# A change to a kernel

A Trainium2 kernel in raw Bass. Each change is traced through the code before it is run; then its result is given, and at the end why.

## The inputs

From the reference program:

~~~python
D_MODEL = 1024
BATCH = 1
SEQ = 512
DEPTH = 2
N_MIXERS = 2
N_NSA_LAYERS = (DEPTH + 1) // 2
N_DIFF_LAYERS = DEPTH // 2
EPS = 1e-6
ROPE_THETA = 500000.0
ROT_FRACTION_DIV = 4
D_FF = 4 * D_MODEL
NEG_INF = -1e30
BIG = 1e9
NSA_HEAD_DIM = 64
NSA_HEADS = D_MODEL // NSA_HEAD_DIM
NSA_KV_GROUPS = 4
NSA_HPG = NSA_HEADS // NSA_KV_GROUPS
CMP_BLOCK = 32
CMP_STRIDE = 16
CMP_HIDDEN = 4 * NSA_HEAD_DIM
SLC_BLOCK = 64
SLC_TOPK = 16
WINDOW = 512
NSA_Q_BLOCK = 32
NSA_KV_WIDTH = NSA_KV_GROUPS * NSA_HEAD_DIM
NSA_IN_SPLITS = [NSA_HEADS * NSA_HEAD_DIM] + [NSA_KV_WIDTH] * 6 + [NSA_HEADS * 3]
NSA_IN_WIDTH = sum(NSA_IN_SPLITS)
DIFF_HEAD_DIM = 64
DIFF_HEADS = D_MODEL // (2 * DIFF_HEAD_DIM)
DIFF_IN_WIDTH = 3 * D_MODEL
ATTN_Q_BLOCK = 128
kernel_name = "hybrid_nsa_diffattn_sqrelu"
_drawn_inputs = setup_inputs
def setup_inputs(seed: int = 0) -> dict:
    key = jax.random.key(seed)
    ks = list(jax.random.split(key, 24))
    nrm = lambda k, shape, s: jax.random.normal(k, shape, jnp.float32) * s
    LA, LB, hd = N_NSA_LAYERS, N_DIFF_LAYERS, NSA_HEAD_DIM
    return {
        "x": nrm(ks[0], (BATCH, SEQ, D_MODEL), 1.0),
        "attn_norm_g": 1.0 + nrm(ks[1], (DEPTH, D_MODEL), 0.02),
        "mlp_norm_g": 1.0 + nrm(ks[2], (DEPTH, D_MODEL), 0.02),
        "nsa_w_in": nrm(ks[3], (LA, D_MODEL, NSA_IN_WIDTH), D_MODEL ** -0.5),
        "nsa_ck_pos": nrm(ks[4], (LA, CMP_BLOCK, hd), 0.1),
        "nsa_ck_w1": nrm(ks[5], (LA, CMP_BLOCK * hd, CMP_HIDDEN), (CMP_BLOCK * hd) ** -0.5),
        "nsa_ck_w2": nrm(ks[6], (LA, CMP_HIDDEN, hd), CMP_HIDDEN ** -0.5),
        "nsa_cv_pos": nrm(ks[7], (LA, CMP_BLOCK, hd), 0.1),
        "nsa_cv_w1": nrm(ks[8], (LA, CMP_BLOCK * hd, CMP_HIDDEN), (CMP_BLOCK * hd) ** -0.5),
        "nsa_cv_w2": nrm(ks[9], (LA, CMP_HIDDEN, hd), CMP_HIDDEN ** -0.5),
        "nsa_w_out": nrm(ks[10], (LA, D_MODEL, D_MODEL), D_MODEL ** -0.5),
        "diff_w_in": nrm(ks[11], (LB, D_MODEL, DIFF_IN_WIDTH), D_MODEL ** -0.5),
        "diff_lq1": nrm(ks[12], (LB, DIFF_HEAD_DIM), 0.1),
        "diff_lk1": nrm(ks[13], (LB, DIFF_HEAD_DIM), 0.1),
        "diff_lq2": nrm(ks[14], (LB, DIFF_HEAD_DIM), 0.1),
        "diff_lk2": nrm(ks[15], (LB, DIFF_HEAD_DIM), 0.1),
        "diff_subln_g": 1.0 + nrm(ks[16], (LB, 2 * DIFF_HEAD_DIM), 0.02),
        "diff_w_out": nrm(ks[17], (LB, D_MODEL, D_MODEL), D_MODEL ** -0.5),
        "mlp_w_up": nrm(ks[18], (DEPTH, D_MODEL, D_FF), D_MODEL ** -0.5),
        "mlp_w_down": nrm(ks[19], (DEPTH, D_FF, D_MODEL), D_FF ** -0.5),
        "final_norm_g": 1.0 + nrm(ks[20], (D_MODEL,), 0.02),
    }
def setup_inputs(seed=0):
    import zlib
    import numpy as np
    out = dict(_drawn_inputs(seed))
    spreads = {}
    factors = {'attn_norm_g': 4.751,
     'nsa_ck_pos': 8.0,
     'diff_lq1': 2.945,
     'diff_lq2': 200.0,
     'diff_lk2': 2.707,
     'diff_subln_g': 78.694,
     'final_norm_g': 25.757}
    for name, (base, spread) in spreads.items():
        noise = np.random.default_rng([zlib.crc32(name.encode()), seed]).standard_normal(out[name].shape)
        drawn = base * np.exp(spread * noise) if base else spread * noise
        out[name] = __import__('jax').numpy.asarray(drawn.astype(out[name].dtype))
    for name, factor in factors.items():
        out[name] = (out[name] * factor).astype(out[name].dtype)
    return out
~~~

## The kernel

This version passes the check below. Parts that the changes do not touch are left out, as marked.

~~~python
import math
from contextlib import ExitStack
import numpy as np
import concourse.bass as bass
from concourse import mybir
F32 = mybir.dt.float32
F32R = mybir.dt.float32r
BF16 = mybir.dt.bfloat16
ALU = mybir.AluOpType
ACT = mybir.ActivationFunctionType
X = mybir.AxisListType.X
P = 128
S = 512
D = 1024
T = S // P
KT = D // P
NB = 512
HD = 64
GROUPS = 4
HPG = 4
NC = 32
ROT = 16
# ... lines 23 to 25 left out
DH = 8
EPS = 1e-6
SCALE = HD ** -0.5
# ... lines 29 to 33 left out
C_ID, C_MASK, C_COS, C_SIN, C_CCOS, C_CSIN, C_CADD, C_CMUL, C_END = (
# ... lines 35 to 37 left out
B_MLP0, B_DIFF, B_OUT1, B_MLP1, B_ALL = 9, 25, 31, 33, 49
G_CMP, G_W1K, G_W1V, G_SLC, G_WIN, G_Q, G_GATE, G_OUT0 = 0, 4, 5, 6, 10, 14, 22, 26
G_MLP0, G_DIFF, G_OUT1, G_MLP1 = 34, 66, 90, 98
def build(nc, a, out):
    with ExitStack() as ctx:
        def sb(name, shape, dt=F32):
            return ctx.enter_context(nc.sbuf_tensor(name, shape, dt))
        def sem(name):
            return ctx.enter_context(nc.semaphore(name))
        x_res = sb("x_res", [P, T, D])
        act_hi = sb("act_hi", [P, KT, S], F32R)
        act_lo = sb("act_lo", [P, KT, S], F32R)
        w_raw = sb("w_raw", [P, 4, 1024])
        w_hi = sb("w_hi", [P, 2, 4096], F32R)
        w_lo = sb("w_lo", [P, 2, 4096], F32R)
        kst = sb("kst", [P, 2, 2, 2, S], F32R)
        ar_r = sb("ar_r", [P, 8192], F32R)
        ar_f = sb("ar_f", [P, 10240])
        o_buf = sb("o_buf", [P, S])
        rtmp = sb("rtmp", [P, 256])
        cst = sb("cst", [P, C_END])
        vec = sb("vec", [P, V_END])
        ident_b = sb("ident_b", [P, P], BF16)
        mask_b = sb("mask_b", [P, P], BF16)
        lam2 = sb("lam2", [P, 2])
        st = sb("st", [P, 96])
        ps = ctx.enter_context(nc.psum_tensor("ps", [P, 8, NB], F32))
        ident = cst[:, C_ID:C_ID + P]
# ... lines 66 to 70 left out
        y_buf = ar_f[:, 8192:9216]
        z_buf = ar_f[:, 9216:10240]
        x_cmp = ar_f[:, 8192:10240].rearrange("p (j c) -> p j c", j=16)
        q_raw = ar_f[:, 0:4096].rearrange("p (t c) -> p t c", t=T)
        k_raw = ar_f[:, 4096:6144].rearrange("p (b t c) -> p b t c", b=2, t=T)
        lamv_in = ar_f[:, 7168:7424]
        gate = ar_f[:, 7424:7616].rearrange("p (t c) -> p t c", t=T)
        gate_st = ar_f[:, 7616:7664].rearrange("p (t c) -> p t c", t=T)
# ... lines 79 to 85 stand in the diff
        tail_raw = ar_f[:, 0:384]
        w2_raw = ar_f[:, 384:640]
        relu_b = ar_f[:, 0:1024].rearrange("p (u c) -> p u c", u=2)
        sq_b = ar_f[:, 1024:2048].rearrange("p (u c) -> p u c", u=2)
# ... lines 90 to 96 stand in the diff
        v_st = ar_r[:, 4096:5120].rearrange("p (t b c) -> p t b c", t=T, b=2)
        kc = ar_r[:, 5120:5376].rearrange("p (z c) -> p z c", z=2)
        vc = ar_r[:, 5376:5504]
        vc_st = ar_r[:, 5504:5632]
        vc_rep = ar_r[:, 5632:6144].rearrange("p (g c) -> p g c", g=GROUPS)
        q_stack = ar_r[:, 6144:8192].rearrange("p (h q) -> p h q", h=HPG)
        k_stack = kst[:, 0]
# ... lines 104 to 108 left out
        a_lo = ar_r[:, 4096:8192].rearrange("p (f c) -> p f c", f=8)
        dv_all = ar_r[:, :].rearrange("p (t h c) -> p t h c", t=T, h=DH)
# ... lines 111 to 123 stand in the diff
        c_st = sb("c_st", [P, 4, 16])
        one = sb("one", [P, 1])
        nmax4, rsum4, rinv4 = st[:, 60:64], st[:, 64:68], st[:, 68:72]
        subg = sb("subg", [P, 1])
        x_landed = [sem(f"x_landed{t}") for t in range(T)]
        cst_landed, small_landed, gfin_landed = sem("cst_landed"), sem("small_landed"), sem("gfin_landed")
        part_landed = [sem(f"part_landed{j}") for j in range(4)]
        stored = [sem(f"stored{u}") for u in range(2)]
        hi_split, lo_split = sem("hi_split"), sem("lo_split")
        small_hi, small_lo = sem("small_hi"), sem("small_lo")
        tok_done, tok_free = sem("tok_done"), sem("tok_free")
# ... lines 135 to 142 left out
        cmp_ready = sem("cmp_ready")
        gate_tanh = sem("gate_tanh")
        lam_arg, lam_exp = sem("lam_arg"), sem("lam_exp")
        roped, gates_ready, gate_staged, stage_hi, stage_filled, st_turned, stacked_a, stacked_v = (
            sem(n) for n in ("roped", "gates_ready", "gate_staged", "stage_hi", "stage_filled", "st_turned",
                             "stacked_a", "stacked_v"))
        v_staged, cs_done, cs_sub, cs_exp, cs_coef, pc_ready, pc_turned, pc_hi, pc_lo = (
            sem(n) for n in ("v_staged", "cs_done", "cs_sub", "cs_exp", "cs_coef", "pc_ready", "pc_turned",
                             "pc_hi", "pc_lo"))
        cs_masked, cs_max, cs_sum, cs_inv = (sem(n) for n in ("cs_masked", "cs_max", "cs_sum", "cs_inv"))
# ... lines 153 to 166 stand in the diff
            def __init__(self, eng, s):
                self.eng, self.s, self.base, self.loop = eng, s, 0, 0
            def after(self, ins):
                ins.then_inc(self.s, 1)
                self.base += 1
                self.eng.wait_ge(self.s, self.loop + self.base)
            def enter(self, i, per):
                self.loop, self.at, self.per = i * per, self.base, per
            def leave(self, count):
                assert self.base == self.at + self.per, (self.base - self.at, self.per)
                self.base, self.loop = self.at + self.per * count, 0
        SLOT0 = -22
        UNITS = 2 * HPG * T
        L_MAX, L_EXP, L_NORM, L_TURN, L_SPLIT, L_PV = 1, 2, 3, 4, 5, 6
        TURNS = (-19, -17, -15, -13, -11, -9, -7, 0)
        def at(gg, per, n):
            g, off = gg
            assert isinstance(g, int) or off * per + n > 0, (off, per, n)
            return g * per + (off * per + n)
        def place(gg, per, n):
            return gg[0] * per + (gg[1] * per + n)
        def first(gg):
            return isinstance(gg[0], int) and sum(gg) == 0
# ... lines 190 to 204 stand in the diff
            if isinstance(par, int):
                return kst[:, par, z, br, 0:n]
# ... lines 207 to 212 stand in the diff
        def part_source(n, j):
            if n in (B_W1K, B_W1V):
# ... lines 215 to 234 left out
        def _(sp):
            for t in range(T):
                sp.dma_start(x_res[:, t, :], a["x"][P * t:P * (t + 1), :]).then_inc(x_landed[t], 16)
            def load(n, j, src):
                if not isinstance(n, int) or n > 0:
                    sp.wait_ge(lo_split, n * 4 + (j - 3))
                if len(src.shape) == 3 and src.shape[1] == 4:
                    dst = w_raw[:, j, :].rearrange("p (k c) -> p k c", k=4)
                else:
                    dst = w_raw[:, j, :].rearrange("p (k c) -> p k c", k=2)
# ... lines 245 to 265 left out
        def _(pool):
# ... lines 267 to 275 left out
            def hold(s, value):
                if not isinstance(value, int) or value > 0:
                    pool.wait_ge(s, value).then_inc(pool_passed, 1)
# ... lines 279 to 323 left out
            def slot(gg, k):
                if 0 <= k - L_NORM < UNITS:
                    norm_probs(gg, k - L_NORM)
                if k + 2 in TURNS:
                    fill(gg, TURNS.index(k + 2))
                if k == 3:
                    stage_values(gg, 0)
                if k == 7:
                    stage_values(gg, 1)
                if k == 10:
                    hold(cs_coef, at(gg, 1, 1))
                    ef = c_sc.rearrange("p (r n) -> p r n", n=NC)
                    pool.tensor_tensor(ef, ef, c_st[:, 3, :].unsqueeze(2).broadcast_to([P, 16, NC]),
# ... lines 337 to 355 stand in the diff
        def _(act):
            order = Order(act, act_order)
# ... lines 358 to 395 left out
            def split_next(n, j, wait):
                if j == 0:
                    act.wait_ge(*wait)
                split_hi(n, j)
# ... lines 400 to 441 left out
            def exps(gg, v):
# ... lines 443 to 445 left out
                act.activation(probs[:, v % 4, 0:n], ps[:, v % 4, 0:n], ACT.Exp, bias=nmax4[:, v % 4:v % 4 + 1],
                               accum_out=rsum4[:, v % 4:v % 4 + 1]).then_inc(exp_done, 1)
# ... lines 448 to 465 left out
            def slot(gg, k):
                if 0 <= k - L_SPLIT < UNITS:
                    turned_hi(gg, k - L_SPLIT)
                if 0 <= k - L_EXP < UNITS:
                    exps(gg, k - L_EXP)
                if k - 1 in TURNS and TURNS.index(k - 1) not in (1, 3):
                    stack(gg, TURNS.index(k - 1))
                if k == 8:
                    act.wait_ge(cs_sub, at(gg, 1, 1))
                    act.activation(c_sc, c_sc, ACT.Exp).then_inc(cs_exp, 1)
                if k == 12:
                    act.wait_ge(pc_turned, at(gg, 1, 1))
                    act.copy(pct[0], ps[:, 7, :]).then_inc(pc_hi, 1)
                if k >= 14 and (k - 14) % 8 == 0:
# ... lines 480 to 486 stand in the diff
                split_next(B_MLP0, j, (tok_done, G_OUT0 + 4))
            norm_tail(4, G_OUT0 + 4)
            def relu(u, u_abs):
# ... lines 490 to 494 left out
                act.activation(a_hi[:, u, :], relu_b[:, u % 2, :], ACT.Square).then_inc(a_hi_done, 1)
# ... lines 496 to 514 left out
            for b in range(6):
                prev = (tok_done, G_DIFF + 4 * b)
# ... lines 517 to 565 stand in the diff
            mlp_layer(B_MLP1, G_MLP1, 32, "end")
            for t in range(T):
                act.wait_ge(tok_free, G_MLP1 + 28 + t + 1)
                if t:
                    act.wait_ge(ss_done, 16 + t)
                act.activation(y_buf, x_res[:, t, :], ACT.Square, accum_out=ss[:, 16 + t:17 + t]).then_inc(ss_done, 1)
        @block.vector
        def _(dve):
            order = Order(dve, dve_order)
            def sub(out_, in0, hi):
                return dve.tensor_tensor(out_, in0, hi.bitcast(F32), ALU.subtract)
# ... lines 577 to 611 left out
            for m in range(4):
# ... lines 613 to 620 left out
                for gl in range(2):
                    r, g = HD * gl, 2 * (m % 2) + gl
                    src = ps[r:r + HD, bank, :].rearrange("p (n b) -> p b n", b=16)
                    for par in range(2):
                        for jh in range(2):
                            pos = vec[r:r + HD, V_POS + 32 * v + 16 * par + 8 * jh:V_POS + 32 * v + 16 * par + 8 * jh + 8]
                            ins = dve.tensor_tensor(
# ... lines 628 to 650 left out
            def rope_small(dst, src, cos, sin, tmp):
                h = ROT // 2
                dve.tensor_tensor(tmp[..., 0:h], src[..., h:ROT], sin[..., 0:h], ALU.mult)
                dve.tensor_tensor(dst, src[..., 0:ROT], cos, ALU.mult)
                order.after(dve.tensor_tensor(tmp[..., h:ROT], src[..., 0:h], sin[..., h:ROT], ALU.mult))
                return dve.tensor_tensor(dst, dst, tmp, ALU.add)
            def rope_out(dst, src, t, u):
                n, h = src.shape[1], ROT // 2
                cos = tab(C_COS + ROT * t, ROT).unsqueeze(1).broadcast_to([P, n, ROT])
                sin = tab(C_SIN + ROT * t, ROT).unsqueeze(1).broadcast_to([P, n, ROT])
                tmp = rtmp[:, 128 * u:128 * u + ROT * n].rearrange("p (n r) -> p n r", r=ROT)
                dve.tensor_tensor(tmp[:, :, 0:h], src[:, :, h:ROT], sin[:, :, 0:h], ALU.mult)
                dve.tensor_tensor(tmp[:, :, h:ROT], src[:, :, 0:h], sin[:, :, h:ROT], ALU.mult)
                dve.tensor_tensor(dst[:, :, 0:ROT], src[:, :, 0:ROT], cos, ALU.mult)
                ins = dve.tensor_copy(dst[:, :, ROT:], src[:, :, ROT:])
                return ins, lambda: dve.tensor_tensor(dst[:, :, 0:ROT], dst[:, :, 0:ROT], tmp, ALU.add)
# ... lines 667 to 750 left out
            def slot(gg, k):
# ... lines 752 to 773 left out
                if k == 7:
                    dve.wait_ge(cs_max, at(gg, 1, 1))
                    dve.tensor_tensor(er, er, c_st[:, 0, :].unsqueeze(2).broadcast_to([P, 16, NC]),
                                      ALU.subtract).then_inc(cs_sub, 1)
                if k == 9:
                    dve.wait_ge(cs_sum, at(gg, 1, 1))
                    dve.reciprocal(c_st[:, 2, :], c_st[:, 1, :]).then_inc(cs_inv, 1)
                if k - 1 in TURNS and TURNS.index(k - 1) in (1, 3):
                    stack(gg, TURNS.index(k - 1))
                if k == 12:
                    dve.wait_ge(pc_hi, at(gg, 1, 1))
                    sub(pct[1], ps[:, 7, :], pct[0]).then_inc(pc_lo, 1)
                if k >= 15 and (k - 15) % 8 == 0:
# ... lines 787 to 793 stand in the diff
                dve.tensor_tensor(xs, ps[:, bank, :], xs, ALU.add).then_inc(tok_free, 1)
            def norm_tail(q0):
# ... lines 796 to 829 left out
            for b in range(6):
                for t in range(T):
                    split_lo(B_DIFF + b + 1, t)
                    gr = G_DIFF + 4 * b + t
                    dve.wait_ge(tok_done, gr + 1)
# ... lines 835 to 915 stand in the diff
            dve.wait_ge(gfin_landed, 16)
            for t in range(T):
# ... lines 918 to 920 left out
                dve.scalar_tensor_tensor(out=fin[:, t % 2, :], in0=x_res[:, t, :], scalar=rstd[:, 16 + t:17 + t],
                                         in1=gfin, op0=ALU.mult, op1=ALU.mult).then_inc(z_done, 1)
        @block.tensor
        def _(pe):
            def mm(o, l, r, start, stop):
                return pe.matmul(o, l, r, start=start, stop=stop)
            def product(o, pairs, start=True, stop=True):
                for i, (l, r) in enumerate(pairs):
                    ins = mm(o, l, r, start and i == 0, stop and i == len(pairs) - 1)
                return ins
# ... lines 931 to 940 left out
            def token_group(gr, bank, sl, t, n=NB, w=None):
                wh = (lambda k: w_hi[:, sl, NB * k:NB * (k + 1)]) if w is None else (lambda k: w[:, 0, n * k:n * (k + 1)])
                wl = (lambda k: w_lo[:, sl, NB * k:NB * (k + 1)]) if w is None else (lambda k: w[:, 1, n * k:n * (k + 1)])
                pairs = []
# ... lines 945 to 1063 left out
            def slot(gg, k):
                if 0 <= k < UNITS:
                    scores(gg, k)
                if 0 <= k - L_TURN < UNITS:
                    turn(gg, k - L_TURN)
                v = k - L_PV
                if 0 <= v < UNITS and v % 4 == 3:
                    values(gg, v // 8, v // 4 % 2)
                if k in TURNS:
                    turn_stack(gg, TURNS.index(k))
                if 2 <= k < 6:
                    block_scores(gg, k - 2)
                if k == 11:
                    pe.wait_ge(pc_ready, at(gg, 1, 1))
# ... lines 1078 to 1084 stand in the diff
            for t in range(T):
                norm_turn(4 + t, t)
            pe.wait_ge(act_ready, 8)
            def mlp_step(n, gr, up):
                for c in range(4):
                    sl = (B_MLP0 + c) % 2
                    whole(n + c)
                    for j in range(4):
# ... lines 1093 to 1104 left out
                        pairs = []
# ... lines 1106 to 1113 left out
                        ins.then_inc(tok_done, 1)
# ... lines 1115 to 1119 left out
            mlp_layer(B_MLP0, G_MLP0, 0)
            for t in range(T):
# ... lines 1122 to 1174 stand in the diff
            for t in range(T):
                norm_turn(12 + t, t)
# ... lines 1177 to 1209 left out
        one = np.asarray(pos).reshape(16, 2, HD).transpose(2, 1, 0).reshape(HD, 32)
# ... lines 1211 to 1214 left out
    ins = {
        "x": np.asarray(x)[0], "consts": _constants(), "vectors": vectors,
        "w_in": np.asarray(nsa_w_in)[0], "ck_w1": np.asarray(nsa_ck_w1)[0], "ck_w2": np.asarray(nsa_ck_w2)[0],
        "cv_w1": np.asarray(nsa_cv_w1)[0], "cv_w2": np.asarray(nsa_cv_w2)[0], "w_out": np.asarray(nsa_w_out)[0],
        "diff_in": np.asarray(diff_w_in)[0], "diff_out": np.asarray(diff_w_out)[0],
        "w_up": np.asarray(mlp_w_up), "w_down": np.asarray(mlp_w_down),
# ... lines 1221 to 1223 left out
    ins = {n: np.ascontiguousarray(v) for n, v in ins.items()}
# ... lines 1225 to 1231 left out
~~~

## The check

Each version is built for the chip and then run in the instruction-level simulator with its race detector on. The run must end, and the outputs must be finite and agree with the reference within bounds. A version can fail by a data race, a semaphore race, a deadlock, NaN or inf, wrong values, a read of memory that it has not written, or a refusal by the build. The simulator fills memory that was never written with NaN and refuses most reads of bytes that still belong to an earlier tile. The race detector takes semaphore waits and drains, with what follows from them, as order. Queue order serves between TensorE's matmuls and transposes, except in the row-tile case below; on another engine it does not order a compute instruction's write after an earlier compute instruction's read, whatever the distance. It also counts as data races, when nothing orders them, two engines on one PSUM bank and 32-partition quadrant, reads included; two matmuls from different row tiles of one tiling mode into one bank and quadrant; and two Pool instructions in which different Q7 cores both read or both write the same 16 partitions, the cores being counted from each operand's start partition. A wait on an engine's compute instruction covers its earlier compute instructions. Most reads of SBUF or PSUM bytes last written under another tensor's name are refused, padding included.

## Change 1, to the kernel above

~~~diff
--- before.py
+++ after.py
@@ -79,7 +79,6 @@
         stage = ar_f[:, 6144:7168].rearrange("p (u t c) -> p u t c", u=2, t=T)
         c_sc = ar_f[:, 7680:8192]
         probs = ar_f[:, 8192:10240].rearrange("p (u k) -> p u k", u=4)
-        prob = ar_f[:, 8192:10240].rearrange("p (u b k) -> p u b k", u=2, b=2)
         g_h, g_a, g_b = (ar_f[:, 6144 + 256 * i:6400 + 256 * i] for i in range(3))
         kc_f = ar_f[:, 6912:6976]
         kc_r = ar_f[:, 6976:7040]
@@ -90,7 +89,6 @@
         gfin = ar_f[:, 2048:3072]
         fin = ar_f[:, 3072:5120].rearrange("p (u c) -> p u c", u=2)
         dk_raw = ar_f[:, 4096:8192].rearrange("p (t c) -> p t c", t=T)
-        d_st = ar_f[:, 9216:10240].rearrange("p (t z c d) -> p t z c d", t=T, z=2, c=2)
         xc_hi = [ar_r[:, 4096 * v:4096 * v + 2048].rearrange("p (j c) -> p j c", j=16) for v in range(2)]
         xc_lo = [ar_r[:, 4096 * v + 2048:4096 * v + 4096].rearrange("p (j c) -> p j c", j=16) for v in range(2)]
         v_all = ar_r[:, 0:4096].rearrange("p (t b g c) -> p t b g c", t=T, b=2, g=GROUPS)
@@ -111,13 +109,10 @@
         slot0 = [w_hi[:, 0, :], w_lo[:, 0, :]]
         pct = [s[:, 3328:3840] for s in slot0]
         dq_stack = w_hi[:, 0, 1024:2048].rearrange("p (c q) -> p c q", c=2)
-        dv_st = w_hi[:, 0, 2048:3072].rearrange("p (t c) -> p t c", t=T)
+        dk_stage = w_lo[:, 0, 1024:3072].rearrange("p (c z t d) -> p c z t d", c=2, z=2, t=T)
+        dq_stage = w_lo[:, 0, 3072:4096].rearrange("p (a t c d) -> p a t c d", a=2, t=2, c=2)
         dpt = [s[:, 0:1024].rearrange("p (u c) -> p u c", u=2) for s in slot0]
         ss, ms, rstd = st[:, 0:20], st[:, 20:40], st[:, 40:60]
-        nmax = st[:, 60:64].rearrange("p (u b) -> p u b", u=2)
-        rsum = st[:, 64:68].rearrange("p (u b) -> p u b", u=2)
-        rinv = st[:, 68:72].rearrange("p (u b) -> p u b", u=2)
-        coef = st[:, 72:76].rearrange("p (u b) -> p u b", u=2)
         d_ss, d_ms, d_rs = st[:, 76:80], st[:, 80:84], st[:, 84:88]
         half = st[:, 88:92]
         lam_s = st[:, 92:96]
@@ -153,14 +148,15 @@
         s_done, max_done, exp_done, rinv_done, normed, p_turned, pt_hi, pt_lo = (
             sem(n) for n in ("s_done", "max_done", "exp_done", "rinv_done", "normed", "p_turned", "pt_hi", "pt_lo"))
         pv_done, o_half, o_sum, o_hi, o_lo = (sem(n) for n in ("pv_done", "o_half", "o_sum", "o_hi", "o_lo"))
-        d_rest, d_roped, d_turned, d_hi, d_lo, dv_staged = (
-            sem(n) for n in ("d_rest", "d_roped", "d_turned", "d_hi", "d_lo", "dv_staged"))
-        ds_done, dmax_done, dexp_done, dcoef_done, dp1_done, da_done, dp_turned, dpt_hi, dpt_lo = (
-            sem(n) for n in ("ds_done", "dmax_done", "dexp_done", "dcoef_done", "dp1_done", "da_done", "dp_turned",
+        d_roped, dq_hi, dk_filled, dq_filled, dk_turned, dq_turned, dk_stacked_a, dk_stacked_v, dq_stacked = (
+            sem(n) for n in ("d_roped", "dq_hi", "dk_filled", "dq_filled", "dk_turned", "dq_turned", "dk_stacked_a",
+                             "dk_stacked_v", "dq_stacked"))
+        ds_done, dmax_done, dexp_done, drinv_done, dp1_done, da_done, dp_turned, dpt_hi, dpt_lo = (
+            sem(n) for n in ("ds_done", "dmax_done", "dexp_done", "drinv_done", "dp1_done", "da_done", "dp_turned",
                              "dpt_hi", "dpt_lo"))
-        dpv_done, do_free, d_ss_done, d_ms_done, d_rs_done, dy_done, do_turned, dz_done, do_hi, do_lo = (
+        dpv_done, do_free, d_ss_done, d_ms_done, d_rs_done, dy_done, do_turned, do_hi, do_lo = (
             sem(n) for n in ("dpv_done", "do_free", "d_ss_done", "d_ms_done", "d_rs_done", "dy_done", "do_turned",
-                             "dz_done", "do_hi", "do_lo"))
+                             "do_hi", "do_lo"))
         dve_order, act_order, pool_order = sem("dve_order"), sem("act_order"), sem("pool_order")
         pool_passed = sem("pool_passed")
         class Order:
@@ -190,15 +186,17 @@
         def await_(eng, s, value):
             if not isinstance(value, int) or value > 0:
                 return eng.wait_ge(s, value)
-        def windows(eng, slot):
-            for k in range(SLOT0, SLOT0 + UNITS):
-                slot((0, 0), k)
-            with eng.Fori(0, GROUPS - 1) as g:
-                for k in range(SLOT0, SLOT0 + UNITS):
-                    slot((g, 0), k + UNITS)
-                    slot((g, 1), k)
-            for k in range(SLOT0, SLOT0 + UNITS):
-                slot((GROUPS - 1, 0), k + UNITS)
+        def windows(eng, slot, s0, units, spans, count):
+            def window(groups):
+                for k in range(s0, s0 + units):
+                    for span, gg in groups:
+                        slot(gg, k + units * span)
+            for m in range(spans - 1):
+                window([(w, (m - w, 0)) for w in reversed(range(m + 1))])
+            with eng.Fori(0, count - spans + 1) as g:
+                window([(w, (g, spans - 1 - w)) for w in reversed(range(spans))])
+            for m in range(count, count + spans - 1):
+                window([(w, (m - w, 0)) for w in reversed(range(m - count + 1, spans))])
         def keys(gg, z, br, n=S):
             g, off = gg
             par = (g + off) % 2
@@ -207,6 +205,12 @@
             return kst[:, bass.ds(par, 1), z, br, 0:n].rearrange("p o c -> p (o c)")
         def unit(v):
             return v // 8, v // 4 % 2, v % 4, P * (v % 4 + 1)
+        D_SLOT0, D_UNITS, D_SPANS = -10, 2 * T, 4
+        D_TURN_K, D_TURN_Q = (-8, -7, -6, -5), (-4, -1)
+        D_P1, D_A, D_TURN, D_SPLIT, D_PV, D_OUT, D_SS = 4, 5, 6, 7, 8, 9, 10
+        D_MS, D_Y, D_OUT_TURN, D_OUT_SPLIT = 17, 18, 20, 21
+        def tile_at(k, lag):
+            return (k - lag) // 2 if 0 <= k - lag < 2 * T and (k - lag) % 2 == 0 else None
         def cols(w, c0, j):
             return w[256 * j:256 * (j + 1), c0:c0 + NB].rearrange("(k p) c -> p k c", p=P)
         CMP0, SLC0, WIN0, TAIL0 = D, D + 512, D + 1024, D + 1536
@@ -337,19 +341,45 @@
                                        ALU.mult).then_inc(pc_ready, 1)
                 if first(gg) and k == SLOT0 + UNITS - 1:
                     pool.wait_ge(roped, 16)
-            windows(pool, slot)
+            windows(pool, slot, SLOT0, UNITS, 2, GROUPS)
             for q in range(4, 12):
                 norm_stat(q)
-            with pool.Fori(0, DH) as h:
-                pool.wait_ge(d_turned, h * 2 + 1)
-                pool.tensor_copy(dv_st, dv_all[:, :, bass.ds(h, 1), :].bitcast(F32).rearrange("p t o c -> p t (o c)")
-                                 ).then_inc(dv_staged, 1)
-                for i in range(T):
-                    pool.wait_ge(dcoef_done, h * 4 + (i + 1)).then_inc(pool_passed, 1)
-                    p = prob[:, i % 2, 1, 0:P * (i + 1)]
-                    pool.tensor_scalar(p, p, coef[:, i % 2, 1:2], 1.0, ALU.mult, ALU.mult).then_inc(dp1_done, 1)
-                pool.wait_ge(d_ms_done, h + 1)
-                pool.tensor_tensor(d_rs, d_ms, half, ALU.pow).then_inc(d_rs_done, 1)
+            pool.wait_ge(d_roped, 16)
+            pool.wait_ge(tok_done, G_OUT1)
+            def fill_keys(hh, e):
+                c, z = e // 2, e % 2
+                src = dk_raw[:, :, bass.ds(place(hh, P, HD * c), HD)].unsqueeze(2).broadcast_to([P, T, 2, HD])
+                hi, dst = (dk_stage[:, c, zz].rearrange("p t (u d) -> p t u d", u=2) for zz in (0, z))
+                hold(dk_turned, at(hh, 4, e + 1 - 4))
+                if z == 0:
+                    pool.tensor_tensor(dst, src, one[:, :].unsqueeze(2).unsqueeze(2).broadcast_to([P, T, 2, HD]),
+                                       ALU.mult).then_inc(dk_filled, 1)
+                else:
+                    hold(dk_filled, at(hh, 4, e))
+                    pool.tensor_tensor(dst, src, hi.bitcast(F32), ALU.subtract).then_inc(dk_filled, 1)
+            def fill_queries(hh, a):
+                hold(dq_turned, at(hh, 2, a + 1 - 2))
+                hi, lo = dq_stage[:, a, :, :, 0:HD], dq_stage[:, a, :, :, HD:P]
+                src = q_raw[:, 2 * a:2 * a + 2, bass.ds(place(hh, P, 0), P)].rearrange("p t (c d) -> p t c d", c=2)
+                pool.tensor_tensor(hi, src, one[:, :].unsqueeze(2).unsqueeze(2).broadcast_to([P, 2, 2, HD]),
+                                   ALU.mult).then_inc(dq_hi, 1)
+                hold(dq_hi, at(hh, 2, a + 1))
+                pool.tensor_tensor(lo, src, hi.bitcast(F32), ALU.subtract).then_inc(dq_filled, 1)
+            def d_slot(hh, k):
+                i = tile_at(k, D_P1)
+                if i is not None:
+                    hold(drinv_done, at(hh, D_UNITS, 2 * i + 2))
+                    u = (2 * i + 1) % 4
+                    p = probs[:, u, 0:P * (i + 1)]
+                    pool.tensor_scalar(p, p, rinv4[:, u:u + 1], lam2[:, 1:2], ALU.mult, ALU.mult).then_inc(dp1_done, 1)
+                if k == D_MS:
+                    hold(d_ms_done, at(hh, 1, 1))
+                    pool.tensor_tensor(d_rs, d_ms, half, ALU.pow).then_inc(d_rs_done, 1)
+                if k + 2 in D_TURN_K:
+                    fill_keys(hh, D_TURN_K.index(k + 2))
+                if k + 2 in D_TURN_Q:
+                    fill_queries(hh, D_TURN_Q.index(k + 2))
+            windows(pool, d_slot, D_SLOT0, D_UNITS, D_SPANS, DH)
             for q in range(12, 20):
                 norm_stat(q)
         @block.scalar
@@ -480,7 +510,7 @@
                     out_half(gg, (k - 14) // 8)
                 if k >= 16 and (k - 16) % 8 == 0:
                     out_hi(gg, (k - 16) // 8)
-            windows(act, slot)
+            windows(act, slot, SLOT0, UNITS, 2, GROUPS)
             for j in range(4):
                 split_next(B_OUT0 + 1, j, (pv_done, 8 * GROUPS))
             for j in range(4):
@@ -517,49 +547,49 @@
                 if b < 6:
                     for j in range(4):
                         split_next(B_DIFF + b + 1, j, prev)
-            with act.Fori(0, DH) as h:
-                act.wait_ge(d_roped, h + 1)
-                for z, raw in enumerate((q_raw, dk_raw)):
-                    act.copy(d_st[:, :, z, :, ROT:], raw[:, :, bass.ds(h * P, P)].rearrange(
-                        "p t (c d) -> p t c d", c=2)[:, :, :, ROT:]).then_inc(d_rest, 1)
-                act.wait_ge(d_turned, h * 2 + 1)
-                act.mul(dq_stack[0:HD, 0, :], ps[0:HD, 0, :], SCALE)
-                act.mul(dq_stack[HD:P, 1, :], ps[HD:P, 0, :], SCALE).then_inc(d_hi, 1)
-                act.wait_ge(d_turned, h * 2 + 2)
-                for c in range(2):
-                    for r in (0, HD):
-                        ins = act.copy(k_stack[r:r + HD, 0, c, :], ps[HD * c:HD * (c + 1), 1, :])
-                ins.then_inc(d_hi, 1)
-                def d_exps(i):
+            def d_stack_queries(hh, a):
+                act.wait_ge(dq_turned, at(hh, 2, a + 1))
+                await_(act, ds_done, at(hh, D_UNITS, 4 * (a + 1) - D_UNITS))
+                act.mul(dq_stack[:, :, 2 * P * a:2 * P * (a + 1)],
+                        ps[:, (7, 5)[a], :].rearrange("p (c q) -> p c q", c=2), SCALE).then_inc(dq_stacked, 1)
+            def d_exps(hh, u):
+                i, c, n = u // 2, u % 2, P * (u // 2 + 1)
+                act.wait_ge(dmax_done, at(hh, D_UNITS, u + 1))
+                await_(act, dp_turned if c else da_done, at(hh, T, i - 1))
+                act.activation(probs[:, u % 4, 0:n], ps[:, u % 4, 0:n], ACT.Exp, bias=nmax4[:, u % 4:u % 4 + 1],
+                               accum_out=rsum4[:, u % 4:u % 4 + 1]).then_inc(dexp_done, 1)
+            def d_slot(hh, k):
+                i = tile_at(k, D_SPLIT)
+                if i is not None:
+                    act.wait_ge(dp_turned, at(hh, T, i + 1))
+                    await_(act, dpv_done, at(hh, T, i - 1))
                     n = P * (i + 1)
-                    act.wait_ge(dmax_done, h * 4 + (i + 1))
-                    if i >= 2:
-                        act.wait_ge(dp_turned, h * 4 + (i - 1))
-                    for c in range(2):
-                        act.activation(prob[:, i % 2, c, 0:n], ps[:, 2 * (i % 2) + c, 0:n], ACT.Exp,
-                                       bias=nmax[:, i % 2, c:c + 1],
-                                       accum_out=rsum[:, i % 2, c:c + 1]).then_inc(dexp_done, 1)
-                def d_turned_hi(i):
-                    n = P * (i + 1)
-                    act.wait_ge(dp_turned, h * 4 + (i + 1))
-                    if i >= 2:
-                        act.wait_ge(dpv_done, h * 4 + (i - 1))
-                    act.copy(dpt[0][:, i % 2, 0:n], ps[:, 4 + i % 2, 0:n]).then_inc(dpt_hi, 1)
-                for i in range(T):
-                    d_exps(i)
-                    if i >= 1:
-                        d_turned_hi(i - 1)
-                d_turned_hi(T - 1)
-                for i in range(T):
-                    act.wait_ge(do_free, h * 4 + (i + 1))
-                    act.activation(y_buf[:, P * i:P * (i + 1)], o_buf[:, P * i:P * (i + 1)], ACT.Square,
+                    act.copy(dpt[0][:, i % 2, 0:n], ps[:, 4, 0:n]).then_inc(dpt_hi, 1)
+                if 0 <= k - L_EXP < D_UNITS:
+                    d_exps(hh, k - L_EXP)
+                i = tile_at(k, D_SS)
+                if i is not None:
+                    act.wait_ge(do_free, at(hh, T, i + 1))
+                    if i == 0:
+                        await_(act, d_ms_done, at(hh, 1, 0))
+                    cols_ = bass.ds(place(hh, P, 0), P)
+                    act.activation(dk_raw[:, i, cols_], q_raw[:, i, cols_], ACT.Square,
                                    accum_out=d_ss[:, i:i + 1]).then_inc(d_ss_done, 1)
-                act.wait_ge(dz_done, h + 1)
-                act.copy(act_hi[:, bass.ds(h, 1), :].rearrange("p o c -> p (o c)"), o_buf[:, :]).then_inc(do_hi, 1)
+                if k - 1 in D_TURN_K[::2]:
+                    e = D_TURN_K.index(k - 1)
+                    act.wait_ge(dk_turned, at(hh, 4, e + 1))
+                    act.copy(keys(hh, 0, e // 2), ps[:, 7, :]).then_inc(dk_stacked_a, 1)
+                if k - 1 in D_TURN_Q:
+                    d_stack_queries(hh, D_TURN_Q.index(k - 1))
+                if k == D_OUT_SPLIT:
+                    act.wait_ge(do_turned, at(hh, 1, 1))
+                    act.activation(act_hi[:, bass.ds(place(hh, 1, 0), 1), :].rearrange("p o c -> p (o c)"), ps[:, 5, :],
+                                   ACT.Copy, scale=subg[:, 0:1]).then_inc(do_hi, 1)
+            windows(act, d_slot, D_SLOT0, D_UNITS, D_SPANS, DH)
             act.dma_start(gfin, a["final_g"].partition_broadcast(P).rearrange("p o c -> p (o c)")
                           ).then_inc(gfin_landed, 16)
             for j in range(4):
-                split_next(B_OUT1 + 1, j, (do_lo, DH))
+                split_next(B_OUT1 + 1, j, (dpv_done, T * DH))
             for j in range(4):
                 split_next(B_MLP1, j, (tok_done, G_OUT1 + 4))
             norm_tail(12, G_OUT1 + 4)
@@ -787,7 +817,7 @@
                     out_sum(gg, (k - 15) // 8)
                 if k >= 17 and (k - 17) % 8 == 0:
                     out_lo(gg, (k - 17) // 8)
-            windows(dve, slot)
+            windows(dve, slot, SLOT0, UNITS, 2, GROUPS)
             def residual(gr, bank, t, dh):
                 dve.wait_ge(tok_done, gr + 1)
                 xs = x_res[:, t, NB * dh:NB * (dh + 1)]
@@ -835,81 +865,64 @@
                     src = ps[:, gr % 4, :]
                     if b < 4:
                         raw = q_raw if b < 2 else dk_raw
-                        dve.tensor_copy(raw[:, t, NB * (b % 2):NB * (b % 2 + 1)], src).then_inc(tok_free, 1)
+                        ins, last = rope_out(raw[:, t, NB * (b % 2):NB * (b % 2 + 1)].rearrange("p (h d) -> p h d", d=HD),
+                                             src.rearrange("p (h d) -> p h d", d=HD), t, t % 2)
+                        ins.then_inc(tok_free, 1)
+                        dve.wait_ge(tok_free, gr + 1)
+                        last().then_inc(d_roped, 1)
                     else:
                         v = dv_all[:, t, 4 * (b - 4):4 * (b - 3), :]
                         vp = src.rearrange("p (h c) -> p h c", h=4)
                         order.after(dve.tensor_copy(v[:, :, 0:P], vp))
                         sub(v[:, :, P:2 * P], vp, v[:, :, 0:P]).then_inc(tok_free, 1)
-            rd = rtmp[:, 0:128].rearrange("p (t c r) -> p t c r", t=T, c=2)
-            rd2 = rtmp[:, 128:256].rearrange("p (t c r) -> p t c r", t=T, c=2)
-            with dve.Fori(0, DH) as h:
-                order.enter(h, 2 + 4 + 0)
-                cd = cos4.unsqueeze(2).broadcast_to([P, T, 2, ROT])
-                sd = sin4.unsqueeze(2).broadcast_to([P, T, 2, ROT])
-                for z, raw, tmp in ((0, q_raw, rd), (1, dk_raw, rd2)):
-                    ins = rope_small(d_st[:, :, z, :, 0:ROT],
-                                     raw[:, :, bass.ds(h * P, P)].rearrange("p t (c d) -> p t c d", c=2), cd, sd, tmp)
-                ins.then_inc(d_roped, 1)
-                dve.wait_ge(d_hi, h * 2 + 1)
-                for c in range(2):
-                    r = HD * c
-                    ins = dve.scalar_tensor_tensor(out=dq_stack[HD - r:P - r, c, :], in0=ps[r:r + HD, 0, :], scalar=SCALE,
-                                                   in1=dq_stack[r:r + HD, c, :].bitcast(F32), op0=ALU.mult,
-                                                   op1=ALU.subtract)
-                ins.then_inc(d_lo, 1)
-                dve.wait_ge(d_hi, h * 2 + 2)
-                for c in range(2):
-                    for r in (0, HD):
-                        ins = sub(k_stack[r:r + HD, 1, c, :], ps[HD * c:HD * (c + 1), 1, :],
-                                  k_stack[0:HD, 0, c, :])
-                ins.then_inc(d_lo, 1)
-                def d_max(i):
-                    b = 2 * (i % 2)
-                    dve.wait_ge(ds_done, h * 4 + (i + 1))
-                    dve.tensor_reduce(nmax[:, i % 2, :], ps[:, b:b + 2, 0:P * (i + 1)], X, ALU.max, negate=True
+            def d_slot(hh, k):
+                if 0 <= k - L_NORM < D_UNITS:
+                    u = k - L_NORM
+                    dve.wait_ge(dexp_done, at(hh, D_UNITS, u + 1))
+                    await_(dve, da_done, at(hh, T, u // 2 - 1))
+                    dve.reciprocal(rinv4[:, u % 4:u % 4 + 1], rsum4[:, u % 4:u % 4 + 1]).then_inc(drinv_done, 1)
+                if 0 <= k - L_MAX < D_UNITS:
+                    u = k - L_MAX
+                    dve.wait_ge(ds_done, at(hh, D_UNITS, u + 1))
+                    dve.tensor_reduce(nmax4[:, u % 4:u % 4 + 1], ps[:, u % 4, 0:P * (u // 2 + 1)], X, ALU.max, negate=True
                                       ).then_inc(dmax_done, 1)
-                def d_turned_lo(i):
+                i = tile_at(k, D_A)
+                if i is not None:
+                    n, u = P * (i + 1), 2 * i % 4
+                    dve.wait_ge(dp1_done, at(hh, T, i + 1))
+                    dve.wait_ge(drinv_done, at(hh, D_UNITS, 2 * i + 1))
+                    dve.scalar_tensor_tensor(out=probs[:, u + 1, 0:n], in0=probs[:, u, 0:n], scalar=rinv4[:, u:u + 1],
+                                             in1=probs[:, u + 1, 0:n], op0=ALU.mult, op1=ALU.add).then_inc(da_done, 1)
+                i = tile_at(k, D_SPLIT)
+                if i is not None:
                     n = P * (i + 1)
-                    dve.wait_ge(dpt_hi, h * 4 + (i + 1))
-                    sub(dpt[1][:, i % 2, 0:n], ps[:, 4 + i % 2, 0:n], dpt[0][:, i % 2, 0:n]).then_inc(dpt_lo, 1)
-                def d_out(i):
-                    dve.wait_ge(dpv_done, h * 4 + (i + 1))
-                    dve.tensor_reduce(o_buf[:, P * i:P * (i + 1)],
-                                      ps[:, 6 + i % 2, 0:256].rearrange("p (z c) -> p c z", z=2), X, ALU.add
-                                      ).then_inc(do_free, 1)
-                d_max(0)
-                for i in range(T):
-                    n = P * (i + 1)
-                    dve.wait_ge(dexp_done, h * 8 + (2 * i + 2))
-                    order.after(dve.reciprocal(rinv[:, i % 2, :], rsum[:, i % 2, :]))
-                    dve.tensor_tensor(coef[:, i % 2, :], rinv[:, i % 2, :], lam2[:, :], ALU.mult).then_inc(dcoef_done, 1)
-                    if i >= 1:
-                        d_turned_lo(i - 1)
-                    if i < T - 1:
-                        d_max(i + 1)
-                    dve.wait_ge(dp1_done, h * 4 + (i + 1))
-                    dve.wait_ge(dcoef_done, h * 4 + (i + 1))
-                    dve.scalar_tensor_tensor(out=prob[:, i % 2, 0, 0:n], in0=prob[:, i % 2, 0, 0:n],
-                                             scalar=coef[:, i % 2, 0:1], in1=prob[:, i % 2, 1, 0:n],
-                                             op0=ALU.mult, op1=ALU.add).then_inc(da_done, 1)
-                    if i >= 2:
-                        d_out(i - 2)
-                d_turned_lo(T - 1)
-                d_out(T - 2)
-                d_out(T - 1)
-                dve.wait_ge(d_ss_done, h * 4 + 4)
-                dve.tensor_scalar(d_ms, d_ss, 1.0 / P, EPS, ALU.mult, ALU.add).then_inc(d_ms_done, 1)
-                dve.wait_ge(d_rs_done, h + 1)
-                o4 = o_buf[:, :].rearrange("p (t c) -> p t c", t=T)
-                dve.tensor_tensor(o4, o4, d_rs.unsqueeze(2).broadcast_to([P, T, P]), ALU.mult).then_inc(dy_done, 1)
-                dve.wait_ge(do_turned, h + 1)
-                dve.tensor_scalar(o_buf[:, :], ps[:, 4, :], subg[:, 0:1], None, ALU.mult).then_inc(dz_done, 1)
-                dve.wait_ge(do_hi, h + 1)
-                hh = bass.ds(h, 1)
-                sub(act_lo[:, hh, :].rearrange("p o c -> p (o c)"), o_buf[:, :],
-                    act_hi[:, hh, :].rearrange("p o c -> p (o c)")).then_inc(do_lo, 1)
-            order.leave(DH)
+                    dve.wait_ge(dpt_hi, at(hh, T, i + 1))
+                    sub(dpt[1][:, i % 2, 0:n], ps[:, 4, 0:n], dpt[0][:, i % 2, 0:n]).then_inc(dpt_lo, 1)
+                i = tile_at(k, D_OUT)
+                if i is not None:
+                    dve.wait_ge(dpv_done, at(hh, T, i + 1))
+                    dve.tensor_reduce(q_raw[:, i, bass.ds(place(hh, P, 0), P)],
+                                      ps[:, 6, 256 * (i % 2):256 * (i % 2 + 1)].rearrange("p (z c) -> p c z", z=2), X,
+                                      ALU.add).then_inc(do_free, 1)
+                if k - 1 in D_TURN_K[1::2]:
+                    e = D_TURN_K.index(k - 1)
+                    dve.wait_ge(dk_turned, at(hh, 4, e + 1))
+                    dve.tensor_copy(keys(hh, 1, e // 2), ps[:, 5, :]).then_inc(dk_stacked_v, 1)
+                if k == D_MS:
+                    dve.wait_ge(d_ss_done, at(hh, T, T))
+                    dve.tensor_scalar(d_ms, d_ss, 1.0 / P, EPS, ALU.mult, ALU.add).then_inc(d_ms_done, 1)
+                if k == D_Y:
+                    dve.wait_ge(d_rs_done, at(hh, 1, 1))
+                    dve.tensor_tensor(o_buf[:, :].rearrange("p (t c) -> p t c", t=T), q_raw[:, :, bass.ds(place(hh, P, 0), P)],
+                                      d_rs.unsqueeze(2).broadcast_to([P, T, P]), ALU.mult).then_inc(dy_done, 1)
+                if k == D_OUT_SPLIT:
+                    dve.wait_ge(do_hi, at(hh, 1, 1))
+                    feat = bass.ds(place(hh, 1, 0), 1)
+                    dve.scalar_tensor_tensor(out=act_lo[:, feat, :].rearrange("p o c -> p (o c)"), in0=ps[:, 5, :],
+                                             scalar=subg[:, 0:1],
+                                             in1=act_hi[:, feat, :].rearrange("p o c -> p (o c)").bitcast(F32),
+                                             op0=ALU.mult, op1=ALU.subtract).then_inc(do_lo, 1)
+            windows(dve, d_slot, D_SLOT0, D_UNITS, D_SPANS, DH)
             out_layer(B_OUT1, G_OUT1)
             norm_tail(12)
             mlp_layer(B_MLP1, G_MLP1, 32, "end")
@@ -1078,7 +1091,7 @@
                     for i in range(T):
                         ins = pe.transpose(ps[:, 7, P * i:P * (i + 1)], c_sc[:, P * i:P * (i + 1)], ident)
                     ins.then_inc(pc_turned, 1)
-            windows(pe, slot)
+            windows(pe, slot, SLOT0, UNITS, 2, GROUPS)
             pe.wait_ge(o_lo, 4 * GROUPS)
             token_block(B_OUT0, G_OUT0)
             token_block(B_OUT0 + 1, G_OUT0 + 4)
@@ -1122,53 +1135,72 @@
                 norm_turn(8 + t, t)
             for b in range(6):
                 token_block(B_DIFF + b, G_DIFF + 4 * b, 2)
-            with pe.Fori(0, DH) as h:
-                pe.wait_ge(d_roped, h + 1)
-                pe.wait_ge(d_rest, h * 2 + 2)
-                for z in range(2):
+            pe.wait_ge(tok_free, G_OUT1)
+            def d_turn_keys(hh, e):
+                pe.wait_ge(dk_filled, at(hh, 4, e + 1))
+                if e < 2:
+                    await_(pe, dq_stacked, at(hh, 2, e - 1))
+                else:
+                    pe.wait_ge((dk_stacked_a, dk_stacked_v)[e % 2], at(hh, 2, 1))
+                for t in range(T):
+                    ins = pe.transpose(ps[:, (7, 5)[e % 2], P * t:P * (t + 1)],
+                                       dk_stage[:, e // 2, e % 2, t, :].bitcast(F32), ident)
+                ins.then_inc(dk_turned, 1)
+            def d_turn_queries(hh, a):
+                pe.wait_ge(dq_filled, at(hh, 2, a + 1))
+                if a == 0:
+                    pe.wait_ge(dk_stacked_a, at(hh, 2, 2))
+                else:
+                    pe.wait_ge(dk_stacked_v, at(hh, 2, 2))
+                    await_(pe, dmax_done, at(hh, D_UNITS, 6 - D_UNITS))
+                for c in range(2):
+                    for t in range(2):
+                        o = P * (2 * c + t)
+                        ins = pe.transpose(ps[:, (7, 5)[a], o:o + P], dq_stage[:, a, t, c, :].bitcast(F32), ident)
+                ins.then_inc(dq_turned, 1)
+            def d_scores(hh, u):
+                i, c, n = u // 2, u % 2, P * (u // 2 + 1)
+                await_(pe, dexp_done, at(hh, D_UNITS, u - 3))
+                if u == 0:
+                    pe.wait_ge(dk_stacked_v, at(hh, 2, 2))
+                if u % 4 == 0:
+                    pe.wait_ge(dq_stacked, at(hh, 2, u // 4 + 1))
+                o = ps[:, u % 4, 0:n]
+                product(o, [(dq_stack[:, c, P * i:P * (i + 1)], keys(hh, z, c, n)) for z in range(2)], stop=False)
+                mm(o[:, n - P:n], ident_b[:, :], mask_b[:, :], False, True).then_inc(ds_done, 1)
+            def d_slot(hh, k):
+                if 0 <= k < D_UNITS:
+                    d_scores(hh, k)
+                i = tile_at(k, D_TURN)
+                if i is not None:
+                    pe.wait_ge(da_done, at(hh, T, i + 1))
+                    await_(pe, dpt_lo, at(hh, T, i))
+                    for j in range(i + 1):
+                        ins = pe.transpose(ps[:, 4, P * j:P * (j + 1)], probs[:, (2 * i + 1) % 4, P * j:P * (j + 1)], ident)
+                    ins.then_inc(dp_turned, 1)
+                i = tile_at(k, D_PV)
+                if i is not None:
+                    pe.wait_ge(dpt_lo, at(hh, T, i + 1))
+                    await_(pe, do_free, at(hh, T, i - 1))
+                    pairs = [(dpt[z][:, i % 2, P * j:P * (j + 1)],
+                              dv_all[:, j, bass.ds(place(hh, 1, 0), 1), :].rearrange("p o c -> p (o c)"))
+                             for j in range(i + 1) for z in range(2)]
+                    product(ps[:, 6, 256 * (i % 2):256 * (i % 2 + 1)], pairs).then_inc(dpv_done, 1)
+                if k in D_TURN_K:
+                    d_turn_keys(hh, D_TURN_K.index(k))
+                if k in D_TURN_Q:
+                    d_turn_queries(hh, D_TURN_Q.index(k))
+                if k == D_OUT_TURN:
+                    pe.wait_ge(dy_done, at(hh, 1, 1))
+                    if not isinstance(hh[0], int) or sum(hh) + 3 < DH:
+                        pe.wait_ge(dk_stacked_v, at(hh, 2, 8))
+                    else:
+                        pe.wait_ge(dq_stacked, 2 * DH)
+                        pe.wait_ge(do_lo, sum(hh))
                     for t in range(T):
-                        ins = pe.transpose(ps[:, z, P * t:P * (t + 1)],
-                                           d_st[:, t, z, :, :].rearrange("p c d -> p (c d)"), ident)
-                    ins.then_inc(d_turned, 1)
-                pe.wait_ge(d_lo, h * 2 + 2)
-                def d_scores(i):
-                    n = P * (i + 1)
-                    if i >= 2:
-                        pe.wait_ge(dexp_done, h * 8 + 2 * (i - 1))
-                    for c in range(2):
-                        o = ps[:, 2 * (i % 2) + c, 0:n]
-                        product(o, [(dq_stack[:, c, P * i:P * (i + 1)], k_stack[:, z, c, 0:n]) for z in range(2)],
-                                stop=False)
-                        ins = mm(o[:, n - P:n], ident_b[:, :], mask_b[:, :], False, True)
-                    ins.then_inc(ds_done, 1)
-                def d_turn(i):
-                    pe.wait_ge(da_done, h * 4 + (i + 1))
-                    if i >= 2:
-                        pe.wait_ge(dpt_lo, h * 4 + (i - 1))
-                    for j in range(i + 1):
-                        ins = pe.transpose(ps[:, 4 + i % 2, P * j:P * (j + 1)], prob[:, i % 2, 0, P * j:P * (j + 1)], ident)
-                    ins.then_inc(dp_turned, 1)
-                def d_values(i):
-                    pe.wait_ge(dpt_lo, h * 4 + (i + 1))
-                    if i == 0:
-                        pe.wait_ge(dv_staged, h + 1)
-                    if i >= 2:
-                        pe.wait_ge(do_free, h * 4 + (i - 1))
-                    pairs = [(dpt[z][:, i % 2, P * j:P * (j + 1)], dv_st[:, j, :]) for j in range(i + 1) for z in range(2)]
-                    product(ps[:, 6 + i % 2, 0:256], pairs).then_inc(dpv_done, 1)
-                d_scores(0)
-                d_scores(1)
-                for i in range(T):
-                    d_turn(i)
-                    if i + 2 < T:
-                        d_scores(i + 2)
-                    if i >= 1:
-                        d_values(i - 1)
-                d_values(T - 1)
-                pe.wait_ge(dy_done, h + 1)
-                for t in range(T):
-                    ins = pe.transpose(ps[:, 4, P * t:P * (t + 1)], o_buf[:, P * t:P * (t + 1)], ident)
-                ins.then_inc(do_turned, 1)
+                        ins = pe.transpose(ps[:, 5, P * t:P * (t + 1)], o_buf[:, P * t:P * (t + 1)], ident)
+                    ins.then_inc(do_turned, 1)
+            windows(pe, d_slot, D_SLOT0, D_UNITS, D_SPANS, DH)
             pe.wait_ge(do_lo, DH)
             token_block(B_OUT1, G_OUT1)
             token_block(B_OUT1 + 1, G_OUT1 + 4)
~~~

### Trace

1. Hunks in order.
- Views: `prob`, `d_st`, `dv_st` and `nmax`/`rsum`/`rinv`/`coef` go. `dk_stage` (w_lo slot 0, 1024:3072) and `dq_stage` (3072:4096) come.
- Semaphores: new `dk_*`, `dq_*`, `drinv_done`; `d_rest`, `d_turned`, `d_hi`, `d_lo`, `dv_staged`, `dcoef_done`, `dz_done` go.
- `windows` takes slot start, units, spans and count; `D_*` slot constants are added.
- Pool: key/query staging, scaling of `probs`, the pow.
- Scalar: query/key stacking, exps, `dpt[0]`, squares into `dk_raw`, `act_hi`; B_OUT1+1 split on `dpv_done`.
- Vector: rope out of PSUM into `q_raw`/`dk_raw`; pipelined max, reciprocal, combine, low split, output sum.
- Tensor: turns in banks 7 and 5, scores in 0-3, probability turns all in bank 4, values all in bank 6 halves, output turn in bank 5.

2. `windows`. With s0=-22, units 32, spans 2, count 4, m=0 gives (0,0), the loop runs g=0..2 with (g,0) at k+32 then (g,1), and m=4 gives (3,0): the old sequence. For heads, s0=-10, 8 units and 4 spans cover k=-10..21. The loop runs g=0..4 with heads g..g+3, and the tail m=8,9,10 finishes heads 5,6,7. Every head gets every k once, older head first in a slot.

3. Does any `at` assert fail in the loop? The smallest offsets are off=0 for k>=14: `at(hh,T,i-1)` at k=14 has i=3, value 2; `at(hh,1,1)` gives 1. The `at(hh,1,0)` for `d_ms_done` is at k=10, off=1, value 1. The query stack has -4+24 and 0+16. All are positive.

4. Rope. Per group: two tmp products, one cos product, a copy that increments `tok_free`, `dve.wait_ge(tok_free, gr + 1)`, then `last()` increments `d_roped`; 4 blocks x 4 = 16, as Pool waits. Is rtmp half u rewritten at t+2 while `last()` of t reads it? The wait at t+1 covers that earlier read, so this closes. tmp is 16*8=128 wide, which fits.

5. Staging. `dk_stage` holds 2*2*4*128 = 2048 elements and `dq_stage` 2*2*2*128 = 1024, so the views match. Pool waits `tok_done` G_OUT1=90, after which block 30's weights in slot 0 are no longer read. Turned keys hold K twice over rows, queries hold hi over lo; summing z=0,1 gives (qhi+qlo)(khi+klo). Pool's own reads of hi before the next head's rewrite are covered by its later `hold(dk_filled, ...)` and `hold(dq_hi, ...)`.

6. Banks 7 and 5. In window H: keys e=0..3 at slots j=2..5, query a=0 at j=6, a=1 at j=1 of window H+1, output turn of head H-3 at j=6. Key e=0 waits `dq_stacked` 2H-1, e=1 waits 2H, e=2 and e=3 their own stackers. Does a=1 overwrite bank 5 under `do_lo` of head H-3 (j=7)? It waits `dmax_done` 8H-2, issued by Vector at j=0 of window H+1, after that `do_lo`. Output turn waits `dk_stacked_v` 2h+8, head h+3's last key. For heads 5..7 it waits `dq_stacked` 16 and `do_lo` h. These close.

7. Scores, probabilities and key parity. Score u waits `dexp_done` u-3, so unit u-4 left its bank. Exp c=0 waits `da_done` i-1, c=1 waits `dp_turned` i-1; slots u%4 are then free. kst parity H%2 is rewritten from j=3 of window H, after head H-2's last score at j=1, through `dk_turned`. The query stack waits `ds_done` 8H-4 and 8H. Bank 4: the turn of tile i waits `dpt_lo` for tile i-1, whose readers are both done.

8. Tail. Squares go to `dk_raw` columns of the same head after `do_free`, past the Pool reads. `gfin` over `q_raw` follows `do_turned`, hence `dy_done`. `d_ss`, `d_ms`, `d_rs`, `o_buf` reuse each have a chain. The printed lines omit what `lam2[:, 0:1]` holds, so its dropped factor is not judged.

9. Bank 6. The writer is `product(ps[:, 6, 256 * (i % 2):256 * (i % 2 + 1)], pairs)`; the reader is Vector's `tensor_reduce` over the same bank, half i%2. Previously tiles alternated banks 6 and 7. Is the value product of tile i ordered against the reduce of tile i-1? The Trainium skill's PSUM page says the collision unit is bank and quadrant, disjoint columns included. Waits before values i: `dpt_lo` i+1 and `do_free` i-1. The latter means only tile i-2 was read.

10. Test with head 0, i=1. Tensor reaches values 1 at k=10: `dpt_lo`>=2, and `do_free` value 0 is skipped. Vector at k=9 issues, in code order, the combine of tile 2, the low split of tile 1 (`dpt_lo`=2), then the output reduce of tile 0. The increment precedes the reduce, so it does not cover it. In Tensor's same slot, turn of tile 2 waits `da_done` 3, the combine at k=9, also before the reduce. The reduce waits only `dpv_done` 1, values 0. So the read of half 0 and the write of half 1 have no order.

11. Middle and last. i=2 at k=12: needs `dpt_lo` 3 (k=11, before reduce 1) and `do_free` 1 (reduce 0). Reduce 1 is unordered. i=3 at k=14: `dpt_lo` 4 (k=13) and `do_free` 2; reduce 2 at k=13 follows the split. Could another head's wait help? Vector's max of the next head follows the reduce in its slot, but Tensor's score waits reach only exp u-4, whose max is older. The `dmax_done` wait at j=1 comes after values 3 at j=0; key turns at j=3 and j=4 wait on Scalar stackers. At i=0 of the next head (k=8, j=2), `do_free` 4h-1 leaves the reduce of tile 3 (k=15, j=1), which again follows nothing waited: the split of tile 0 belongs to the younger head at j=1 and is issued after that reduce, so that one pair is ordered. The three within each head remain open.

12. Slot order gives no cycle: each wait points to an earlier slot or an earlier place in the same slot. Operands read at most one PSUM tensor and Pool touches none. The finding is bank 6: Tensor writes one half while Vector may read the other, with no semaphore between, from head 0's second tile on. It is independent of the data, and the detector counts it whatever the timing. The forecast is a data race on a PSUM bank.

Verdict before the run: it fails with a data race (chance of passing: 5 in 100).

### Result

The version failed with a data race.

~~~text
PsumBankConflict: PSUM bank conflict (core 0): PE WRITE(ps) and the earlier DVE READ(ps) both use PSUM bank 6, partitions 0-31, and nothing orders them: the earlier instruction is DVE instruction #1016 and engine PE is only synchronized with DVE instructions through #1015.
Prior Instruction I-4340 : DVE TensorReduce wait:S[dpv_done]>=1 out=[dt.float32@ar_f_set:[[10240, 128], [1, 128]]] in=[dt.float32@ps_set+3072:[[4096, 128], [1, 128], [128, 2]]] op=AluOpType.add axis=AxisListType.X  update:S[do_free]++1
Current Instruction I-8838 :  PE Matmult wait:S[dpt_lo]>=2 out=[dt.float32@ps_set+3328:[[4096, 128], [1, 256]]] in=[dt.float32r@ar_r_set:[[8192, 128], [1, 256]], dt.float32r@w_hi_set+512:[[8192, 128], [1, 128]]] start_tensor_calc=True stop_tensor_calc=False tile_size=(128, 128) tile_position=(0, 0) 
~~~

## Trying a fix

Steps 9 to 11 found this fault. The message's PE Matmult with `dpt_lo`>=2 is head 0's values 1 on bank 6; the DVE TensorReduce with `dpv_done`>=1 is reduce 0. DVE #1016 lies one past the covered #1015. Values i needs `do_free` at count i.

~~~diff
--- before.py
+++ after.py
@@ -1182,5 +1182,5 @@
                 if i is not None:
                     pe.wait_ge(dpt_lo, at(hh, T, i + 1))
-                    await_(pe, do_free, at(hh, T, i - 1))
+                    await_(pe, do_free, at(hh, T, i))
                     pairs = [(dpt[z][:, i % 2, P * j:P * (j + 1)],
                               dv_all[:, j, bass.ds(place(hh, 1, 0), 1), :].rearrange("p o c -> p (o c)"))
~~~

Each value product now follows the reduce of the tile before it, across heads too. That reduce stands at k=7+2i and the product at k=8+2i, so no cycle arises. Head 0's tile 0 gives count 0 and skips the wait; in the loop it has off=1 and count 4, so the assert holds. No space is added. A hidden later race, or wrong values through the unprinted `lam2`, remains the risk. Chance of passing: 89 in 100.

The patched version passed the check.

The pass confirms, in the simulator, that waiting for `do_free` at count `i` closes the bank 6 conflict and that no deadlock follows. The fault is cured, though no chip ran the version. The packing into halves of bank 6 stays. Given up is the overlap of a value product with the previous tile's reduce. The pass also removes the forecast's doubt about `lam2` in this check.

## Why change 1 failed

The rule is in the message and on the Trainium skill's PSUM page: two engines on one bank and quadrant collide, at disjoint columns and with a read as one party too. Before the change, tiles alternated between banks 6 and 7, so waiting for the reduce two tiles back was enough. On a chip, accesses that overlap raise `PSUM_COLLISION`, and the reader mostly gets wrong data; whether they would overlap was not run.

The trace in hindsight. Steps 9 and 10 decided it: the one-tile-short `do_free` wait, and the split issued before the reduce.

Step 11 overcounts: "The three within each head remain open". For heads 1 to 5, Tensor at j=6 first waits `dk_stacked_v` in the older head's output turn. Vector raises it at j=6, after reduce 1 at j=5, so values 2 are ordered there. All three stay open only for heads 0, 6 and 7. Step 11 also says the tile 3 reduce "follows nothing waited"; the next head's `dpt_lo` wait covers it, as its own next words say.

Step 12 says that each wait points to an earlier slot or an earlier place in the same slot. The output turn's `dk_stacked_v` wait does not: Tensor makes it for the oldest head at j=6, and Vector raises it for the youngest head in that same slot. There is still no cycle, because Vector's stack needs only the key turn of j=5.

The patched version's pass supports the closures of steps 5 to 7 in the simulator. Step 8 left `lam2` open for want of its lines; that pass supports the new use.

To carry over. When tiles that alternated between two PSUM banks are packed into halves of one bank, check that the writer is ordered after the other engine's access to the previous tile in the same quadrants, by a wait of its own or through a chain of waits. For any semaphore offered as cover, check whether its increment is issued before or after that access.
